# Two-layer transformer with three gated attention branches and convolutional feed-forward

A Trainium2 kernel in Tile, and a series of changes to it. Each change is traced through the code, then its result is given.

The kernel runs two layers over 256 rows of width 1024, held as four resident tiles `h[t][q]`. `Stream` loads the weights in chunks through four `raw` buffers. It splits each item into a high and a low part in one of 16 `hl` slots, and `take` and `free` walk these items in plan order. Projections are sums of three matmuls in PSUM, while generators in `Tasks` interleave normalisation, attention and activation work at each `T.tick()`. A modelled clock, the keys of `F` and the count `T.att` decide when a generator goes on; real ordering comes from the dependencies recorded per tile in the order of the code, so a reader has to be issued after its writer.

## The inputs

The reference program's inputs, by name, type and shape:

~~~text
x: float32 [1, 256, 1024]
positions: int32 [1, 256]
ln_in_g: float32 [1024]
ln_in_b: float32 [1024]
w_in: float32 [2, 1024, 4428]
b_f: float32 [2, 4]
kv_norm_g: float32 [2, 256]
w_ukv: float32 [2, 256, 256]
lam_qk: float32 [2, 4, 64]
diff_norm_g: float32 [2, 128]
w_gate: float32 [2, 1024, 3072]
w_br_a: float32 [2, 512, 1024]
w_br_b: float32 [2, 512, 1024]
w_br_c: float32 [2, 512, 1024]
w_out: float32 [2, 1024, 1024]
ln1_g: float32 [2, 1024]
ln1_b: float32 [2, 1024]
w_up: float32 [2, 1024, 5632]
conv_w: float32 [2, 3, 2816]
conv_b: float32 [2, 2816]
w_down: float32 [2, 2816, 1024]
ln2_g: float32 [2, 1024]
ln2_b: float32 [2, 1024]
~~~

## The kernel

This version passes the check below. Parts that the changes do not touch are left out, as marked.

~~~python
import math
from contextlib import ExitStack
import numpy as np
import concourse.bass as bass
import concourse.tile as tile
from concourse import mybir
from concourse._compat import with_exitstack
F32 = mybir.dt.float32
R32 = mybir.dt.float32r
BF16 = mybir.dt.bfloat16
I32 = mybir.dt.int32
AF = mybir.ActivationFunctionType
ALU = mybir.AluOpType
AX = mybir.AxisListType
P = 128
D = 1024
KD = D // P
S = 256
DEPTH = 2
TOPK = 64
LATENT = 256
D_FF = 2816
NPAIR = D_FF // 256
NFT = D_FF // P
ALPHA = (2 * DEPTH) ** 0.25
LN_EPS = 1e-5
RMS_EPS = 1e-6
OFF = dict(aq=0, ak=512, av=1024, af=1536, bq=1540, bc=2052, biq=2308, bik=2820,
           biw=2884, cq=2892, ck=3404, cv=3916)
NG1 = 332
MASKED = -1.0e38
PICKED = -3.0e38
PICK_T = -2.0e38
C_ID, C_TRI, C_M01, C_INVF, C_COL, C_BM, C_W = 0, 128, 256, 512, 528, 534, 538
HL_BUFS = 16
RAW_BUFS = 4
S4_BUFS = 9
S2_BUFS = 6
S1_BUFS = 7
SM_BUFS = 28
def const_array():
    c = np.zeros((P, C_W), np.float32)
    i = np.arange(P)
    c[:, C_ID:C_ID + P] = np.eye(P, dtype=np.float32)
    c[:, C_TRI:C_TRI + P] = (i[:, None] <= i[None, :])
    c[:, C_M01 + P:C_M01 + 2 * P] = (i[None, :] > i[:, None])
    c[:, C_INVF:C_INVF + 16] = (500000.0 ** (-np.arange(16) / 16.0)).astype(np.float32)[None]
    j = i % 4
    c[:, C_COL + 0] = j == 0
    c[:, C_COL + 1] = j == 1
    c[:, C_COL + 2] = j >= 2
    c[:, C_COL + 3] = j < 2
    c[:, C_COL + 4] = -1.0 * (j == 2)
    c[:, C_COL + 5] = -1.0 * (j == 3)
    for h in range(4):
        c[:, C_BM + h] = (i // 4) == h
    return c
def stream_plan():
    plan = []
    def add(n, kts, cols=512, k0=0):
        step = 2 if cols <= 512 else 1
        for k in range(k0, k0 + kts, step):
            plan.append((n, k, step, cols))
    add("bq", 8)
    add("g1", 8, NG1)
    for n in ("biq", "cq", "ck", "cv", "aq", "ak", "av"):
        add(n, 8)
    for b in (1, 0):
        for nh in range(2):
            add(f"gate{b}{nh}", 8)
            add(f"br{b}{nh}", 4)
    for nh in range(2):
        add(f"gate2{nh}", 8)
    for nh in range(2):
        add(f"br2{nh}", 4)
    for k0 in (0, 4):
        for nh in range(2):
            add(f"out{nh}", 4, 512, k0)
    downs = {j: [j - 1] for j in range(1, NPAIR)}
    downs[NPAIR - 2] = []
    downs[NPAIR - 1] = [NPAIR - 3, NPAIR - 2, NPAIR - 1]
    for j in range(NPAIR):
        add(f"up{j}", 8)
        for d in downs.get(j, []):
            add(f"down{d}", 2, 1024)
    return plan, downs
class Stream:
    def __init__(self, nc, ve, sc, clocks, flat, raw_pool, hl_pool, plan):
        self.nc, self.flat, self.raw_pool, self.hl_pool = nc, flat, raw_pool, hl_pool
        self.ve, self.sc, self.clocks = ve, sc, clocks
        self.hold = False
        self.dma_clk, self.free_at, self.split_at = 0.0, {}, {}
        self.chunks, self.items = [], []
        off = 0
        for (_, _, kts, cols) in plan:
            n = kts * cols
            c = len(self.chunks)
            self.chunks.append((off, n))
            off += P * n
            w = 512 if cols >= 512 else cols
            for q in range(n // w):
                self.items.append((c, q * w, w))
        self.raw, self.hl = {}, {}
        self.next_dma = self.next_split = self.used = self.freed = 0
    def dma(self):
        if self.next_dma < len(self.chunks):
            c = self.next_dma
            off, n = self.chunks[c]
            t = self.raw_pool.tile([P, 1024], F32, name=f"raw{c}", tag="raw")
            src = bass.AP(tensor=self.flat.tensor, offset=off, ap=[[n, P], [1, n]])
            self.nc.sync.dma_start(t[:, :n], src)
            self.dma_clk = max(self.dma_clk, self.split_at.get(c - RAW_BUFS, 0)) + 1600
            self.clocks.done[t.name] = self.dma_clk + 2000
            self.raw[c] = t
            self.next_dma += 1
    def split(self, lo=None):
        i = self.next_split
        if i >= len(self.items):
            return
        c, q, w = self.items[i]
        t = self.hl_pool.tile([P, 2, 512], R32, name=f"hl{i}", tag="hl")
        r = self.raw[c][:, q:q + w]
        clk = self.clocks.clk
        clk["ACT"] = max(clk["ACT"], self.free_at.get(i - HL_BUFS, 0))
        self.sc.activation(t[:, 0, :w], r, AF.Copy)
        (lo or self.ve).tensor_tensor(t[:, 1, :w], r, t[:, 0, :w].bitcast(F32), ALU.subtract)
        self.hl[i] = t
        self.next_split += 1
        if i + 1 == len(self.items) or self.items[i + 1][0] != c:
            del self.raw[c]
            self.split_at[c] = clk["DVE"]
            self.dma()
    def take(self):
        t = self.hl[self.used]
        self.used += 1
        return t
    def free(self, n=1):
        for _ in range(n):
            del self.hl[self.freed]
            self.free_at[self.freed] = self.clocks.clk["PE"]
            self.freed += 1
        self.refill(2 * n)
    def refill(self, most, lo=None):
        while not self.hold and most > 0 and self.next_split < self.freed + HL_BUFS and self.next_split < len(self.items):
            self.split(lo)
            most -= 1
class Clocks:
    def __init__(self):
        self.clk = dict(PE=0.0, DVE=0.0, ACT=0.0, POOL=0.0)
        self.done = {}
    def cost(self, eng, op, out, args):
        n = math.prod(out.shape[1:])
        if eng == "PE":
            if op == "transpose":
                return 110
            rate = {F32: 4, R32: 1, BF16: 1}[args[1].dtype] / 2.4
            return max(n * rate, 107 if args[1].dtype == R32 else 54)
        if op in ("tensor_reduce", "max", "match_replace", "bn_stats"):
            n = math.prod(args[1].shape[1:])
        if eng == "DVE":
            if op == "reciprocal":
                return 60 + 8 * n
# ... lines 163 to 166 left out
    def note(self, eng, op, args, kw):
        aps = [x for x in list(args) + list(kw.values()) if isinstance(x, bass.AP)]
        if not aps:
            return
        out = aps[0]
        outs = [out.name] + ([kw["accum_out"].name] if "accum_out" in kw else [])
        if op == "dma_start":
            self.done[out.name] = max(self.clk[eng], self.clk["PE"]) + 4000
            return
        start = max([self.clk[eng]] + [self.done.get(x.name, 0) for x in aps[1:]])
        self.clk[eng] = start + self.cost(eng, op, out, aps)
        for o in outs:
            self.done[o] = self.clk[eng] + 150
    def now(self, eng):
        return max(self.clk[eng], self.clk["PE"])
class Engine:
    def __init__(self, real, key, clocks):
        self.real, self.key, self.clocks = real, key, clocks
    def __getattr__(self, op):
        f = getattr(self.real, op)
        def call(*args, **kw):
            f(*args, **kw)
            self.clocks.note(self.key, op, args, kw)
        return call
class Tasks:
    def __init__(self, clocks):
        self.live = []
        self.att = 0
        self.clocks = clocks
    def add(self, g):
        self.live.append(g)
    def tick(self, idle=0):
        self.clocks.clk["PE"] += idle
        for g in list(self.live):
            try:
                next(g)
            except StopIteration:
                self.live.remove(g)
    def until(self, cond):
        n = 0
        while not cond():
            self.tick(300)
            n += 1
            assert n < 2000
def par(*gens):
    gens = list(gens)
    while gens:
        for g in list(gens):
            try:
                next(g)
            except StopIteration:
                gens.remove(g)
        if gens:
            yield
@with_exitstack
def tile_hybrid(ctx: ExitStack, tc: tile.TileContext, a: dict, out: bass.AP):
    nc = tc.nc
    clocks = Clocks()
    ve, sc = Engine(nc.vector, "DVE", clocks), Engine(nc.scalar, "ACT", clocks)
    pe, gp = Engine(nc.tensor, "PE", clocks), Engine(nc.gpsimd, "POOL", clocks)
    cpool = ctx.enter_context(tc.tile_pool(name="cpool", bufs=1))
    rawp = ctx.enter_context(tc.tile_pool(name="rawp", bufs=RAW_BUFS))
    hlp = ctx.enter_context(tc.tile_pool(name="hlp", bufs=HL_BUFS))
    hp = ctx.enter_context(tc.tile_pool(name="hp", bufs=1))
    op = ctx.enter_context(tc.tile_pool(name="op", bufs=3))
    s4 = ctx.enter_context(tc.tile_pool(name="s4", bufs=S4_BUFS))
    s2 = ctx.enter_context(tc.tile_pool(name="s2", bufs=S2_BUFS))
    s1 = ctx.enter_context(tc.tile_pool(name="s1", bufs=S1_BUFS))
    ss = ctx.enter_context(tc.tile_pool(name="ss", bufs=SM_BUFS))
    accp = ctx.enter_context(tc.tile_pool(name="accp", bufs=4, space=bass.MemoryType.PSUM))
    attp = ctx.enter_context(tc.tile_pool(name="attp", bufs=4, space=bass.MemoryType.PSUM))
    ctx.enter_context(tc.manual_schedule())
    T = Tasks(clocks)
    plan, downs = stream_plan()
    W = Stream(nc, ve, sc, clocks, a["w"], rawp, hlp, plan * DEPTH)
    uid = [0]
    def nm(s):
        uid[0] += 1
        return f"{s}_{uid[0]}"
    def acc():
        return accp.tile([P, 512], F32, name=nm("acc"), tag="acc")
    def att():
        while T.att >= 4:
            yield
        T.att += 1
        return attp.tile([P, 512], F32, name=nm("att"), tag="att")
    def att_free():
        T.att -= 1
    def t4(shape, dt=F32, n="t4"):
        return s4.tile(shape, dt, name=nm(n), tag="s4")
    def t2(shape, dt=F32, n="t2"):
        return s2.tile(shape, dt, name=nm(n), tag="s2")
    def small(shape, n="sm"):
        return ss.tile(shape, F32, name=nm(n), tag="sm")
    def t1(shape, n, dt=F32):
        return s1.tile(shape, dt, name=nm(n), tag="s1")
    def bc_load(t, src, n, off=0):
        gp.dma_start(t, bass.AP(tensor=src.tensor, offset=off, ap=[[0, P], [1, n]]))
    def ready(eng, *aps, slack=0):
        while any(clocks.done.get(x.name, 0) > clocks.now(eng) + slack for x in aps):
            yield
    def mm(o, l, r, start, stop=True):
        pe.matmul(o, l, r, start=start, stop=stop, skip_group_check=True)
    def mm3(o, lh, ll, rh, rl, start, stop):
        mm(o, lh, rh, start, False)
        mm(o, ll, rh, False, False)
        mm(o, lh, rl, False, stop)
    h = [[hp.tile([P, 512], F32, name=f"h{t}{q}") for q in range(2)] for t in range(2)]
    cst = cpool.tile([P, C_W], F32, name="cst")
    posi = cpool.tile([P, 2], I32, name="posi")
    xv = a["x"].rearrange("o (t p) d -> p (o t) d", p=P)
    for t in range(2):
        for q in range(2):
            nc.sync.dma_start(h[t][q], xv[:, t, 512 * q:512 * q + 512])
    sc.dma_start(posi, a["positions"].rearrange("o (t p) -> p (o t)", p=P))
    sc.dma_start(cst, a["cst"])
    for _ in range(RAW_BUFS):
        W.dma()
    lng = hp.tile([P, D], F32, name="lng0", tag="lng")
    lnb = hp.tile([P, D], F32, name="lnb0", tag="lnb")
    bc_load(lng, a["ln_in_g"], D)
    bc_load(lnb, a["ln_in_b"], D)
    bf = cpool.tile([P, DEPTH, 4], F32, name="bf")
    kvg = cpool.tile([P, DEPTH, LATENT], F32, name="kvg")
    lamq = t2([P, DEPTH, 256], n="lamq")
    nlam = cpool.tile([P, DEPTH], F32, name="nlam")
    dg = cpool.tile([P, DEPTH, P], F32, name="dg")
    convp = cpool.tile([P, DEPTH, NFT, 4], F32, name="convp")
    bc_load(bf, a["b_f"], DEPTH * 4)
    bc_load(kvg, a["kv_norm_g"], DEPTH * LATENT)
    bc_load(lamq, a["lam_qk"], DEPTH * 256)
    bc_load(dg, a["diff_norm_g"], DEPTH * P)
    gp.dma_start(convp, a["convp"])
    ident = cst[:, C_ID:C_ID + P]
    tri = cst[:, C_TRI:C_TRI + P]
    negid = cpool.tile([P, P], BF16, name="negid")
    m01 = cpool.tile([P, 256], BF16, name="m01")
    m38 = cpool.tile([P, 256], F32, name="m38")
    ones = cpool.tile([P, P], F32, name="ones")
    half_pi = cpool.tile([P, 1], F32, name="half_pi")
    mhalf = cpool.tile([P, 8], F32, name="mhalf")
    ve.memset(ones, 1.0)
    ve.memset(half_pi, math.pi / 2)
    ve.memset(mhalf, -0.5)
    ve.tensor_scalar(negid, ident, MASKED, None, ALU.mult)
    ve.tensor_copy(m01, cst[:, C_M01:C_M01 + 256])
    ve.tensor_scalar(m38, cst[:, C_M01:C_M01 + 256], MASKED, None, ALU.mult)
    posf = cpool.tile([P, 2], F32, name="posf")
    ang = cpool.tile([P, 2, 16], F32, name="ang")
    rn = cpool.tile([P, 2, 16], F32, name="rn")
    cc16 = cpool.tile([P, 2, 32], F32, name="cc16")
    sn16 = cpool.tile([P, 2, 32], F32, name="sn16")
    cc8 = cpool.tile([P, 2, 16], F32, name="cc8")
    sn8 = cpool.tile([P, 2, 16], F32, name="sn8")
    rope_tab = {16: (cc8, sn8), 32: (cc16, sn16)}
    def rotary_tables():
        ve.tensor_copy(posf, posi)
        for t in range(2):
            ve.tensor_scalar(ang[:, t, :], cst[:, C_INVF:C_INVF + 16], posf[:, t:t + 1], None, ALU.mult)
        ve.tensor_scalar(rn, ang, 1.0 / (2 * math.pi), 12582912.0, ALU.mult, ALU.add)
        ve.tensor_scalar(rn, rn, 12582912.0, None, ALU.subtract)
        c1 = 6.28125
        c2 = float(np.float32(np.float32((2 * math.pi - c1) * 2 ** 20).astype(np.int64) / 2.0 ** 20))
        c3 = float(np.float32(2 * math.pi - c1 - c2))
        for c in (c1, c2, c3):
            ve.scalar_tensor_tensor(ang, rn, -c, ang, ALU.mult, ALU.add)
        ve.tensor_scalar(ang, ang, 3.1415925, -3.1415925, ALU.min, ALU.max)
        sc.activation(sn16[:, :, 16:32], ang, AF.Sin)
        ve.scalar_tensor_tensor(ang, ang, -1.0, ang, ALU.mult, ALU.min)
        sc.activation(cc16[:, :, 0:16], ang, AF.Sin, bias=half_pi)
        ve.tensor_scalar(sn16[:, :, 0:16], sn16[:, :, 16:32], -1.0, None, ALU.mult)
        ve.tensor_copy(cc16[:, :, 16:32], cc16[:, :, 0:16])
        for q in range(2):
            ve.tensor_copy(cc8[:, :, 8 * q:8 * q + 8], cc16[:, :, 0:16:2])
            ve.tensor_copy(sn8[:, :, 8 * q:8 * q + 8], sn16[:, :, 16 * q:16 * q + 16:2])
    def lambdas():
        for l in range(DEPTH):
            lam_init = 0.8 - 0.6 * math.exp(-0.3 * l)
            lpr = t1([P, 2, 64], "lpr")
            lsum = small([P, 2], "lsum")
            lq = lamq[:, l, :].rearrange("p (a b c) -> p a b c", a=2, b=2)
            ve.tensor_tensor(lpr, lq[:, :, 0, :], lq[:, :, 1, :], ALU.mult)
            ve.tensor_reduce(lsum, lpr, AX.X, ALU.add)
            sc.activation(lsum, lsum, AF.Exp)
            ve.scalar_tensor_tensor(nlam[:, l:l + 1], lsum[:, 1:2], lam_init, lsum[:, 0:1],
                                    ALU.subtract, ALU.subtract)
            ve.tensor_scalar(dg[:, l, :], dg[:, l, :], 1.0 - lam_init, None, ALU.mult)
    def new_hT():
        return (hp.tile([P, KD, S], R32, name=nm("hTh"), tag="hTh"),
                hp.tile([P, KD, S], R32, name=nm("hTl"), tag="hTl"))
    def ln_half(tb, q, st, bank=None):
        hs = h[tb][q]
        if bank is not None:
            ve.scalar_tensor_tensor(hs, hs, ALPHA, bank, ALU.mult, ALU.add)
        ve.bn_stats(st[:, q, :], hs)
    def ln_apply(tb, st, g, b):
        mv = small([P, 2], "mv")
        ve.bn_aggr(mv, st)
        ve.tensor_scalar(mv[:, 1:2], mv[:, 1:2], LN_EPS, None, ALU.add)
        rs = small([P, 1], "rs")
        gp.tensor_tensor(rs, mv[:, 1:2], mhalf[:, :1], ALU.pow)
        y = h[tb]
        for q in range(2):
            ve.scalar_tensor_tensor(y[q], y[q], mv[:, 0:1], g[:, 512 * q:512 * q + 512], ALU.subtract, ALU.mult)
        for q in range(2):
            ve.scalar_tensor_tensor(y[q], y[q], rs, b[:, 512 * q:512 * q + 512], ALU.mult, ALU.add)
    def transpose4(dst, src, n=4):
        for i in range(n):
            pe.transpose(dst[:, i * P:(i + 1) * P], src[:, i * P:(i + 1) * P], ident)
    def split_out(hi, lo, src):
        sc.activation(hi, src, AF.Copy)
        ve.tensor_tensor(lo, src, hi.bitcast(F32), ALU.subtract)
    def ln_tail(tb, st, hT, g, b, flag):
        ln_apply(tb, st, g, b)
        for q in range(2):
            yield from ready("PE", h[tb][q])
            bk = yield from att()
            transpose4(bk, h[tb][q])
            split_out(hT[0][:, 4 * q:4 * q + 4, tb * P:(tb + 1) * P],
                      hT[1][:, 4 * q:4 * q + 4, tb * P:(tb + 1) * P],
                      bk.rearrange("p (k t) -> p k t", k=4))
            att_free()
        flag.add(tb)
    def unit_x(lhs, kts, ncols):
        bk = [acc(), acc()]
        for k in range(kts):
            w = W.take()
            for tb in range(2):
                lh, ll = lhs(k, tb)
                mm3(bk[tb][:, :ncols], lh, ll, w[:, 0, :ncols], w[:, 1, :ncols], k == 0, k == kts - 1)
                T.tick()
            W.free()
        return bk
    def unit_x_tbfirst(lhs, kts, ncols, ready=None):
        bk = [acc(), acc()]
        ws = [W.take() for _ in range(kts)]
        for tb in range(2):
            if ready:
                T.until(lambda: tb in ready)
            for k in range(kts):
                lh, ll = lhs(k, tb)
                mm3(bk[tb][:, :ncols], lh, ll, ws[k][:, 0, :ncols], ws[k][:, 1, :ncols], k == 0, k == kts - 1)
                if tb == 1:
                    W.free()
                T.tick()
        return bk
    def unit_w(hT, bks):
        for k in range(KD):
            w = W.take()
            for i in range(4):
                o = bks[i // 2][:, (i % 2) * 256:(i % 2) * 256 + 256]
                l = w[:, :, i * P:(i + 1) * P]
                first = k == 0 and i % 2 == 0
                mm(o, l[:, 0, :], hT[0][:, k, :], first, False)
                mm(o, l[:, 1, :], hT[0][:, k, :], False, False)
                mm(o, l[:, 0, :], hT[1][:, k, :], False, k == KD - 1)
                if i % 2:
                    T.tick()
            W.free()
    def rope(s, H, rot):
        cc, sn = rope_tab[rot]
        hf = rot // 2
        x = s.rearrange("p t (h d) -> p t h d", h=H)
        u = t1([P, 2, H, rot], "ru")
        v = t1([P, 2, H, rot], "rv")
        def b(tab):
            return tab.unsqueeze(2).broadcast_to([P, 2, H, tab.shape[-1]])
        ve.tensor_tensor(u, x[:, :, :, 0:rot], b(cc), ALU.mult)
        ve.tensor_tensor(v[:, :, :, 0:hf], x[:, :, :, hf:rot], b(sn[:, :, 0:hf]), ALU.mult)
        ve.tensor_tensor(v[:, :, :, hf:rot], x[:, :, :, 0:hf], b(sn[:, :, hf:rot]), ALU.mult)
        ve.tensor_tensor(x[:, :, :, 0:rot], u, v, ALU.add)
    def layer(l, hT, hflag):
        F = {}
        wu = t2([P, 2, 256], n="wu")
        gp.dma_start(wu, a["w_ukv"][l])
        lhs = lambda k, tb: (hT[0][:, k, tb * P:(tb + 1) * P], hT[1][:, k, tb * P:(tb + 1) * P])
        def evac(bk, ncols=512):
            s = t4([P, 2, ncols])
            for tb in range(2):
                sc.activation(s[:, tb, :], bk[tb][:, :ncols], AF.Copy)
            return s
        def task_g1(g1):
            ssq = small([P, 2], "ssq")
            junk = t2([P, LATENT])
            for tb in range(2):
                sc.activation(junk, g1[:, tb, :LATENT], AF.Square, accum_out=ssq[:, tb:tb + 1])
            ve.tensor_scalar(ssq, ssq, 1.0 / LATENT, RMS_EPS, ALU.mult, ALU.add)
            rr = small([P, 2], "rr")
            gp.tensor_tensor(rr, ssq, mhalf[:, :2], ALU.pow)
            ki = g1[:, :, 256:320]
            rope(ki, 1, 16)
# ... lines 458 to 540 left out
            vb = cpool.tile([P, 2, P], F32, name=nm("vb"), tag="vb")
# ... lines 542 to 548 left out
            kbT = cpool.tile([P, 256], F32, name=nm("kbT"), tag="kbT")
            sc.activation(kbT, bk[:, 0:256], AF.Copy)
            att_free()
            F["kbT"] = kbT
        def task_rope_T(s, H, rot, scale, key):
            yield from ready("DVE", s)
            rope(s, H, rot)
            yield from ready("PE", s)
            o = t4([P, 4, 256])
            def job(tb):
                bk = yield from att()
                transpose4(bk, s[:, tb, :])
                yield from ready("ACT", bk)
                sc.activation(o[:, :, tb * P:(tb + 1) * P], bk.rearrange("p (k t) -> p k t", k=4),
                              AF.Copy, scale=scale)
                att_free()
            yield from par(job(0), job(1))
            F[key] = o
        def need(*keys):
            while any(k not in F for k in keys):
                yield
            for k in keys:
                yield from ready("PE", *(F[k] if isinstance(F[k], tuple) else (F[k],)))
        def task_index():
# ... lines 573 to 602 left out
            sb0 = cpool.tile([P, P], BF16, name=nm("sb0"), tag="sb0")
            sb1 = cpool.tile([P, 256], BF16, name=nm("sb1"), tag="sb1")
            ve.scalar_tensor_tensor(sb0, s0, PICK_T, m01[:, P:256], ALU.is_gt, ALU.add)
            ve.scalar_tensor_tensor(sb1, s1, PICK_T, m01, ALU.is_gt, ALU.add)
            F["sel"] = (sb0, sb1)
        def softmax4(emit, p0, p1, rinv, norm=True):
            def job(qb, ms):
                kw = P * (qb + 1)
# ... lines 611 to 629 left out
        def emit_causal(bk, qb, nmap):
            if qb == 0:
                mm(bk.rearrange("p (n k) -> p n k", n=4), negid,
                   m01[:, P:256].unsqueeze(1).broadcast_to([P, 4, P]), True)
            else:
                v = bk.rearrange("p (n k) -> p n k", n=2)
                mm(v[:, :, P:256], negid, m01[:, P:256].unsqueeze(1).broadcast_to([P, 2, P]), True)
        def transpose_p(p0, p1, q0, q1):
            def job(src, dst, eng):
                bk = yield from att()
                for m in range(4):
                    pe.transpose(bk[:, m * P:(m + 1) * P], src[:, m, :], ident)
                yield from ready("ACT" if eng == 0 else "DVE", bk)
                v = bk.rearrange("p (m t) -> p m t", m=4)
                if eng == 0:
                    sc.activation(dst, v, AF.Copy)
                else:
                    ve.tensor_copy(dst, v)
                att_free()
            yield from par(job(p0, q0[:, :, 0:P], 0), job(p1[:, :, 0:P], q0[:, :, P:256], 1),
                           job(p1[:, :, P:256], q1, 0))
        def pv(q0, q1, vals, key):
            oT = op.tile([P, 2, 4, 256], R32, name=nm("oT"), tag="oT")
            def job(m0):
                bk = yield from att()
                for n in range(2):
                    m = m0 + n
                    mm(bk[:, n * 256:n * 256 + 256], vals(0, m), q0[:, m, :], n == 0)
                    mm(bk[:, n * 256 + P:n * 256 + 256], vals(1, m), q1[:, m, :], False)
                yield from ready("ACT", bk)
                split_out(oT[:, 0, m0:m0 + 2, :], oT[:, 1, m0:m0 + 2, :],
                          bk.rearrange("p (n t) -> p n t", n=2))
                att_free()
            yield from par(job(0), job(2))
            F[key] = oT
        def task_B():
            yield from need("sel", "qbT", "kbT", "vb")
            qbT, kbT, vb, sel = F["qbT"], F["kbT"], F["vb"], F["sel"]
            def emit(bk, qb, ms):
                kw = P * (qb + 1)
                mm(bk.rearrange("p (n k) -> p n k", n=len(ms)), negid,
                   sel[qb].unsqueeze(1).broadcast_to([P, len(ms), kw]), True)
                for n, m in enumerate(ms):
                    mm(bk[:, n * kw:(n + 1) * kw], qbT[:, m, qb * P:(qb + 1) * P], kbT[:, 0:kw], False)
            yield from attend(emit, lambda kb, m: vb[:, kb, :], "oB")
        def attend(emit, vals, key):
            p0 = t2([P, 4, P], n="p0")
            p1 = t4([P, 4, 256], n="p1")
            rinv = small([P, 2, 4], "rinv")
            yield from softmax4(emit, p0, p1, rinv)
            yield from ready("PE", p0, p1)
            q0 = t4([P, 4, 256], n="q0")
            q1 = t2([P, 4, P], n="q1")
            yield from transpose_p(p0, p1, q0, q1)
            yield from ready("PE", q0, q1)
            yield from pv(q0, q1, vals, key)
        def task_A():
            yield from need("qaT", "kaT", "av", "aug")
            qaT, kaT, av = F["qaT"], F["kaT"], F["av"]
            augL, augR = F["aug"]
            def emit(bk, qb, ms):
                kw = P * (qb + 1)
                emit_causal(bk, qb, len(ms))
                mm(bk.rearrange("p (n k) -> p n k", n=len(ms)), augL[:, qb * P:(qb + 1) * P],
                   augR[:, ms[0]:ms[0] + len(ms), 0:kw], False)
                for n, m in enumerate(ms):
                    mm(bk[:, n * kw:(n + 1) * kw], qaT[:, m, qb * P:(qb + 1) * P], kaT[:, m, 0:kw], False)
            yield from attend(emit, lambda kb, m: av[:, kb, m * P:(m + 1) * P], "oA")
        def task_C():
# ... lines 699 to 703 left out
                def emit(bk, qb, ms):
                    kw = P * (qb + 1)
                    emit_causal(bk, qb, len(ms))
                    for n, m in enumerate(ms):
                        mm(bk[:, n * kw:(n + 1) * kw],
                           qcT[64 * c:64 * c + 64, m, qb * P:(qb + 1) * P],
                           kcT[64 * c:64 * c + 64, m, 0:kw], False)
# ... lines 711 to 747 left out
            oT = op.tile([P, 2, 4, 256], R32, name=nm("oT"), tag="oT")
            def job2(qb):
                bk = yield from att()
                transpose4(bk, oc[:, qb, :])
                yield from ready("ACT", bk)
                split_out(oT[:, 0, :, qb * P:(qb + 1) * P], oT[:, 1, :, qb * P:(qb + 1) * P],
                          bk.rearrange("p (n t) -> p n t", n=4))
                att_free()
# ... lines 756 to 782 left out
        lng = hp.tile([P, D], F32, name=nm("lng"), tag="lng")
        lnb = hp.tile([P, D], F32, name=nm("lnb"), tag="lnb")
# ... lines 785 to 787 left out
        def gate():
            bk = unit_x(lhs, KD, 512)
            g = t4([P, 2, 512], n="gs")
            for tb in range(2):
                sc.activation(g[:, tb, :], bk[tb], AF.Sigmoid)
            return g
        def branch(key):
            T.until(lambda: key in F)
            oT = F[key]
            return unit_x(lambda k, tb: (oT[:, 0, k, tb * P:(tb + 1) * P], oT[:, 1, k, tb * P:(tb + 1) * P]),
                          4, 512)
        for key in ("oB", "oA"):
            for nh in range(2):
                g = gate()
                bk = branch(key)
                if key == "oB":
                    mrg[nh] = t4([P, 2, 512], n="mrg")
                    for tb in range(2):
                        ve.tensor_tensor(mrg[nh][:, tb, :], g[:, tb, :], bk[tb], ALU.mult)
                else:
                    for tb in range(2):
                        ve.tensor_tensor(g[:, tb, :], g[:, tb, :], bk[tb], ALU.mult)
                    gp.tensor_tensor(mrg[nh], mrg[nh], g, ALU.add)
        gc = [gate(), gate()]
        mT = [None, None]
        def task_merge(nh, bk):
            m = mrg[nh]
            mT[nh] = op.tile([P, 2, 4, 256], R32, name=nm("mT"), tag="oT")
# ... lines 816 to 818 left out
            for tb in range(2):
                yield from ready("PE", m)
                b2 = yield from att()
                transpose4(b2, m[:, tb, :])
# ... lines 823 to 827 left out
        for nh in range(2):
            bk = branch("oC")
            T.add(task_merge(nh, bk))
        ob = [[acc(), acc()], [acc(), acc()]]
        T.until(lambda: "mT0" in F)
        for nh in range(2):
            for k in range(4):
                w = W.take()
                for tb in range(2):
                    ts = slice(tb * P, (tb + 1) * P)
                    mm3(ob[nh][tb], mT[0][:, 0, k, ts], mT[0][:, 1, k, ts], w[:, 0, :], w[:, 1, :], k == 0, False)
                    T.tick()
                W.free()
        T.until(lambda: "mT1" in F)
        ws = [[W.take() for k in range(4)] for nh in range(2)]
        hT1, flag1 = new_hT(), set()
        for tb in range(2):
            ts = slice(tb * P, (tb + 1) * P)
            st = small([P, 2, 6], "bst")
            for nh in range(2):
                for k in range(4):
                    w = ws[nh][k]
                    mm3(ob[nh][tb], mT[1][:, 0, k, ts], mT[1][:, 1, k, ts], w[:, 0, :], w[:, 1, :], False, k == 3)
                    if tb:
                        W.free()
                    T.tick()
                ln_half(tb, nh, st, ob[nh][tb])
            T.add(ln_tail(tb, st, hT1, lng, lnb, flag1))
        acts = {}
        def get_att():
            g = att()
            while True:
                try:
                    next(g)
                except StopIteration as e:
                    return e.value
                T.tick()
        ws = [W.take() for _ in range(KD)]
        us = []
        for tb in range(2):
            T.until(lambda: tb in flag1)
            bk = acc()
            for k in range(KD):
                ts = slice(tb * P, (tb + 1) * P)
                mm3(bk, hT1[0][:, k, ts], hT1[1][:, k, ts], ws[k][:, 0, :], ws[k][:, 1, :], k == 0, k == KD - 1)
                if tb:
                    W.free()
                T.tick()
            u = t2([P, 512], n="up0")
            sc.activation(u, bk, AF.Copy)
            us.append(u)
        lng = hp.tile([P, D], F32, name=nm("lng"), tag="lng")
        lnb = hp.tile([P, D], F32, name=nm("lnb"), tag="lnb")
        bc_load(lng, a["ln2_g"], D, l * D)
        bc_load(lnb, a["ln2_b"], D, l * D)
        def task_act(j, G, V):
            yield from ready("ACT", G)
            c = t2([P, 2, 256], n="cv")
            cw = lambda f, i: convp[:, l, 2 * j + f, i:i + 1]
            for f in range(2):
                g = G[:, f * 256:f * 256 + 256]
                sc.activation(c[:, f, :], g, AF.Identity, bias=cw(f, 3), scale=cw(f, 2))
            for f in range(2):
                g = G[:, f * 256:f * 256 + 256]
# ... lines 892 to 898 left out
            yield from ready("ACT", c)
            t = t4([P, 2, 2, 256], R32, n="act")
            sc.activation(t[:, 0], c, AF.Copy)
            ve.tensor_tensor(t[:, 1], c, t[:, 0].bitcast(F32), ALU.subtract)
            acts[j] = t
        def task_first():
            G = yield from att()
            V = yield from att()
            for tb in range(2):
                yield from ready("PE", us[tb])
                for i in range(4):
                    o = (G if i < 2 else V)[:, (i % 2) * 256 + tb * P:(i % 2) * 256 + tb * P + P]
                    pe.transpose(o, us[tb][:, i * P:(i + 1) * P], ident)
            yield from task_act(0, G, V)
        dacc = None
        for j in range(NPAIR):
            if j == 0:
                T.add(task_first())
                continue
            G, V = get_att(), get_att()
            unit_w(hT1, [G, V])
            T.add(task_act(j, G, V))
            if j in downs and downs[j] and dacc is None:
                dacc = [[acc(), acc()], [acc(), acc()]]
            last = j == NPAIR - 1
            for d in downs.get(j, []):
                if last and d >= NPAIR - 2:
                    continue
                T.until(lambda: d in acts)
                for f in range(2):
                    for nh in range(2):
                        w = W.take()
                        for tb in range(2):
                            ts = slice(tb * P, (tb + 1) * P)
                            mm3(dacc[nh][tb], acts[d][:, 0, f, ts], acts[d][:, 1, f, ts], w[:, 0, :], w[:, 1, :],
                                d == 0 and f == 0, False)
                            T.tick()
                        W.free()
        ws = {(d, f, nh): W.take() for d in (NPAIR - 2, NPAIR - 1) for f in range(2) for nh in range(2)}
        hT2, flag2 = new_hT(), set()
        for tb in range(2):
            ts = slice(tb * P, (tb + 1) * P)
            st = small([P, 2, 6], "bst")
            for nh in range(2):
                for d in (NPAIR - 2, NPAIR - 1):
                    T.until(lambda: d in acts)
                    for f in range(2):
                        w = ws[d, f, nh]
                        mm3(dacc[nh][tb], acts[d][:, 0, f, ts], acts[d][:, 1, f, ts], w[:, 0, :], w[:, 1, :],
                            False, d == NPAIR - 1 and f == 1)
                        if tb:
                            W.free()
                        T.tick()
                ln_half(tb, nh, st, dacc[nh][tb])
            if l < DEPTH - 1:
                T.add(ln_tail(tb, st, hT2, lng, lnb, flag2))
            else:
                ln_apply(tb, st, lng, lnb)
                for q in range(2):
                    (nc.sync, sc)[q].dma_start(out[0, tb * P:(tb + 1) * P, 512 * q:512 * q + 512],
                                               h[tb][q])
        return hT2, flag2
    hT, hflag = new_hT(), set()
    for tb in range(2):
        st = small([P, 2, 6], "bst")
        for q in range(2):
            ln_half(tb, q, st)
        T.add(ln_tail(tb, st, hT, lng, lnb, hflag))
        T.tick()
        W.refill(4, gp)
    T.until(lambda: len(hflag) == 2)
    W.refill(HL_BUFS)
    rotary_tables()
    lambdas()
    for l in range(DEPTH):
        hT, hflag = layer(l, hT, hflag)
        while T.live:
            if l < DEPTH - 1 and len(hflag) < 2:
                break
            T.tick()
def lay_out(inp):
    plan, _ = stream_plan()
    parts = []
    for l in range(DEPTH):
        w_in = inp["w_in"][l]
        mats = {n: w_in[:, OFF[n]:OFF[n] + 512] for n in ("biq", "bq", "cq", "ck", "cv", "aq", "ak", "av")}
        mats["g1"] = np.concatenate([w_in[:, OFF["bc"]:OFF["bc"] + 256], w_in[:, OFF["bik"]:OFF["bik"] + 64],
                                     w_in[:, OFF["biw"]:OFF["biw"] + 8], w_in[:, OFF["af"]:OFF["af"] + 4]], axis=1)
        for nh in range(2):
            for b, n in enumerate(("w_br_a", "w_br_b", "w_br_c")):
                mats[f"gate{b}{nh}"] = inp["w_gate"][l][:, b * D + nh * 512:b * D + nh * 512 + 512]
                mats[f"br{b}{nh}"] = inp[n][l][:, nh * 512:nh * 512 + 512]
            mats[f"out{nh}"] = inp["w_out"][l][:, nh * 512:nh * 512 + 512]
        for j in range(NPAIR):
            mats[f"up{j}"] = np.concatenate([inp["w_up"][l][:, 256 * j:256 * j + 256],
                                             inp["w_up"][l][:, D_FF + 256 * j:D_FF + 256 * j + 256]], axis=1)
            mats[f"down{j}"] = inp["w_down"][l][256 * j:256 * j + 256, :]
        for (n, k0, kts, cols) in plan:
            m = mats[n][k0 * P:(k0 + kts) * P, :].reshape(kts, P, cols)
            parts.append(m.transpose(1, 0, 2).reshape(-1))
    return np.concatenate(parts)
def kernel(**inputs):
    import concourse.bacc as _bacc
    import concourse.tile as _tile
    from concourse.bass_utils import run_bass_kernel_spmd as _run
    inp = {k: np.asarray(v) for k, v in inputs.items()}
    arrays = {n: np.ascontiguousarray(inp[n]) for n in
              ("x", "positions", "ln_in_g", "ln_in_b", "b_f", "kv_norm_g", "lam_qk", "diff_norm_g",
               "ln1_g", "ln1_b", "ln2_g", "ln2_b")}
    arrays["w"] = lay_out(inp)
    arrays["w_ukv"] = np.ascontiguousarray(
        inp["w_ukv"].reshape(DEPTH, 2, P, 256).transpose(0, 2, 1, 3))
    conv = np.concatenate([inp["conv_w"], inp["conv_b"][:, None, :]], axis=1)
    arrays["convp"] = np.ascontiguousarray(conv.reshape(DEPTH, 4, NFT, P).transpose(3, 0, 2, 1))
    arrays["cst"] = const_array()
    nc = _bacc.Bacc("TRN2", target_bir_lowering=False, num_devices=1)
    aps = {n: nc.dram_tensor(f"in_{n}_dram", v.shape, mybir.dt.from_np(v.dtype), kind="ExternalInput").ap()
           for n, v in arrays.items()}
    out = nc.dram_tensor("out_0_dram", (1, S, D), F32, kind="ExternalOutput").ap()
    with _tile.TileContext(nc) as tc:
        tile_hybrid(tc, aps, out)
    r = _run(nc, [{f"in_{n}_dram": v for n, v in arrays.items()}], core_ids=[0])
    return r.results[0]["out_0_dram"]
~~~

## The check

Each version is built for the chip and then run in the instruction-level simulator with its race detector on. The run must end, and the outputs must be finite and agree with the reference within bounds. A version can fail by a data race (a PSUM bank conflict among them), a semaphore race, a deadlock, NaN or inf, wrong values, a read of memory that it has not written, or a refusal by the build. The simulator fills memory that was never written with NaN and refuses most reads of bytes that still belong to an earlier tile. Tile gives a tile its slot at its first write; tiles of one tag take their slots in the order in which the code first writes them, while other ready work may be reordered; a deadlock over slots is found when the kernel is built.

## Change 1, to the kernel above

~~~diff
--- before.py
+++ after.py
@@ -277,9 +277,9 @@
     xv = a["x"].rearrange("o (t p) d -> p (o t) d", p=P)
     for t in range(2):
         for q in range(2):
-            nc.sync.dma_start(h[t][q], xv[:, t, 512 * q:512 * q + 512])
+            (nc.sync, sc)[q].dma_start(h[t][q], xv[:, t, 512 * q:512 * q + 512])
+    sc.dma_start(cst, a["cst"])
     sc.dma_start(posi, a["positions"].rearrange("o (t p) -> p (o t)", p=P))
-    sc.dma_start(cst, a["cst"])
     for _ in range(RAW_BUFS):
         W.dma()
     lng = hp.tile([P, D], F32, name="lng0", tag="lng")
@@ -292,11 +292,12 @@
     nlam = cpool.tile([P, DEPTH], F32, name="nlam")
     dg = cpool.tile([P, DEPTH, P], F32, name="dg")
     convp = cpool.tile([P, DEPTH, NFT, 4], F32, name="convp")
-    bc_load(bf, a["b_f"], DEPTH * 4)
-    bc_load(kvg, a["kv_norm_g"], DEPTH * LATENT)
-    bc_load(lamq, a["lam_qk"], DEPTH * 256)
-    bc_load(dg, a["diff_norm_g"], DEPTH * P)
-    gp.dma_start(convp, a["convp"])
+    def small_loads():
+        bc_load(bf, a["b_f"], DEPTH * 4)
+        bc_load(kvg, a["kv_norm_g"], DEPTH * LATENT)
+        bc_load(lamq, a["lam_qk"], DEPTH * 256)
+        bc_load(dg, a["diff_norm_g"], DEPTH * P)
+        gp.dma_start(convp, a["convp"])
     ident = cst[:, C_ID:C_ID + P]
     tri = cst[:, C_TRI:C_TRI + P]
     negid = cpool.tile([P, P], BF16, name="negid")
@@ -308,9 +309,15 @@
     ve.memset(ones, 1.0)
     ve.memset(half_pi, math.pi / 2)
     ve.memset(mhalf, -0.5)
-    ve.tensor_scalar(negid, ident, MASKED, None, ALU.mult)
-    ve.tensor_copy(m01, cst[:, C_M01:C_M01 + 256])
-    ve.tensor_scalar(m38, cst[:, C_M01:C_M01 + 256], MASKED, None, ALU.mult)
+    wz = cpool.tile([P, 256], BF16, name="wz")
+    ve.memset(wz, 0.0)
+    wb = accp.tile([P, 512], F32, name="wb", tag="acc")
+    for i in range(24):
+        mm(wb[:, 0:256], wz[:, 0:P], wz, True)
+    def masks():
+        ve.tensor_scalar(negid, ident, MASKED, None, ALU.mult)
+        ve.tensor_copy(m01, cst[:, C_M01:C_M01 + 256])
+        ve.tensor_scalar(m38, cst[:, C_M01:C_M01 + 256], MASKED, None, ALU.mult)
     posf = cpool.tile([P, 2], F32, name="posf")
     ang = cpool.tile([P, 2, 16], F32, name="ang")
     rn = cpool.tile([P, 2, 16], F32, name="rn")
@@ -359,17 +366,25 @@
         if bank is not None:
             ve.scalar_tensor_tensor(hs, hs, ALPHA, bank, ALU.mult, ALU.add)
         ve.bn_stats(st[:, q, :], hs)
-    def ln_apply(tb, st, g, b):
+    def ln_apply(tb, st, g, b, on_dve=True):
         mv = small([P, 2], "mv")
         ve.bn_aggr(mv, st)
         ve.tensor_scalar(mv[:, 1:2], mv[:, 1:2], LN_EPS, None, ALU.add)
         rs = small([P, 1], "rs")
         gp.tensor_tensor(rs, mv[:, 1:2], mhalf[:, :1], ALU.pow)
-        y = h[tb]
+        if on_dve:
+            for q in range(2):
+                y, gq, bq = h[tb][q], g[:, 512 * q:512 * q + 512], b[:, 512 * q:512 * q + 512]
+                ve.scalar_tensor_tensor(y, y, mv[:, 0:1], gq, ALU.subtract, ALU.mult)
+                ve.scalar_tensor_tensor(y, y, rs, bq, ALU.mult, ALU.add)
+            return
+        nmr = small([P, 1], "nmr")
+        ve.scalar_tensor_tensor(nmr, mv[:, 0:1], -1.0, rs, ALU.mult, ALU.mult)
         for q in range(2):
-            ve.scalar_tensor_tensor(y[q], y[q], mv[:, 0:1], g[:, 512 * q:512 * q + 512], ALU.subtract, ALU.mult)
-        for q in range(2):
-            ve.scalar_tensor_tensor(y[q], y[q], rs, b[:, 512 * q:512 * q + 512], ALU.mult, ALU.add)
+            y, gq, bq = h[tb][q], g[:, 512 * q:512 * q + 512], b[:, 512 * q:512 * q + 512]
+            sc.activation(y, y, AF.Identity, bias=nmr, scale=rs)
+            gp.tensor_tensor(y, y, gq, ALU.mult)
+            gp.tensor_tensor(y, y, bq, ALU.add)
     def transpose4(dst, src, n=4):
         for i in range(n):
             pe.transpose(dst[:, i * P:(i + 1) * P], src[:, i * P:(i + 1) * P], ident)
@@ -840,6 +855,7 @@
                 W.free()
         T.until(lambda: "mT1" in F)
         ws = [[W.take() for k in range(4)] for nh in range(2)]
+        W.hold = True
         hT1, flag1 = new_hT(), set()
         for tb in range(2):
             ts = slice(tb * P, (tb + 1) * P)
@@ -853,6 +869,8 @@
                     T.tick()
                 ln_half(tb, nh, st, ob[nh][tb])
             T.add(ln_tail(tb, st, hT1, lng, lnb, flag1))
+        T.tick()
+        W.hold = False
         acts = {}
         def get_att():
             g = att()
@@ -935,6 +953,7 @@
                             T.tick()
                         W.free()
         ws = {(d, f, nh): W.take() for d in (NPAIR - 2, NPAIR - 1) for f in range(2) for nh in range(2)}
+        W.hold = True
         hT2, flag2 = new_hT(), set()
         for tb in range(2):
             ts = slice(tb * P, (tb + 1) * P)
@@ -953,10 +972,12 @@
             if l < DEPTH - 1:
                 T.add(ln_tail(tb, st, hT2, lng, lnb, flag2))
             else:
-                ln_apply(tb, st, lng, lnb)
+                ln_apply(tb, st, lng, lnb, tb == 1)
                 for q in range(2):
                     (nc.sync, sc)[q].dma_start(out[0, tb * P:(tb + 1) * P, 512 * q:512 * q + 512],
                                                h[tb][q])
+        T.tick()
+        W.hold = False
         return hT2, flag2
     hT, hflag = new_hT(), set()
     for tb in range(2):
@@ -965,9 +986,9 @@
             ln_half(tb, q, st)
         T.add(ln_tail(tb, st, hT, lng, lnb, hflag))
         T.tick()
-        W.refill(4, gp)
-    T.until(lambda: len(hflag) == 2)
-    W.refill(HL_BUFS)
+    W.refill(HL_BUFS, gp)
+    small_loads()
+    masks()
     rotary_tables()
     lambdas()
     for l in range(DEPTH):
~~~

The change spreads the input loads over two queues, defers `small_loads` and `masks`, adds warm-up matmuls, gives `ln_apply` an ACT/Pool path, brackets two phases with `W.hold`, and drops the `T.until` on `hflag`. Two things are to be checked: whether every `W.take` after a held phase finds its item already split, and whether `unit_x_tbfirst` reads `hT` only after `ln_tail` has written that half.

While `hold` is false and items remain, the `refill(2)` of each `free()` brings `next_split` up to `freed + 16` and then keeps it there. At either `W.hold = True` eight items have been taken and not freed, so eight split items are left, except at the end of the last layer, where no item remains. The eight `W.free()` calls under the hold split nothing. The next takes are the eight of `up0`, or the eight of `bq` in the following layer, and all of them are in `W.hl`. This place holds.

At the start, `ln_apply` reads `lng`, whose `done` entry is 4000, so the entry of `h[0][0]` lies above 4000. The PE clock holds 24 × 256 / 2.4 = 2560 on top of four short memsets, and `T.tick()` adds 0. Both `ln_tail` generators therefore stop at `yield from ready("PE", h[tb][q])`, with `hflag` empty and `hT` unwritten.

Nothing before `layer` waits for them any more. In `unit_x_tbfirst` the test is `if ready:`, and an empty set is false, so `T.until(lambda: tb in ready)` is skipped. The `mm3` for `tb` 0, `k` 0 reads `hT[0][:, 0, 0:128]` ahead of the `split_out` that first writes it. No earlier write exists to wait for.

Verdict: it reads memory that it has not written, or goes out of bounds.

Result: the version read memory that it had not written, or went out of bounds.

~~~text
RuntimeError: Attempt to read data for sbuf tensor hTh_2_163 (id: 38) accessed memory that's uninitialized
~~~

## Change 2, to the kernel above

This one passes the check and is taken as given; a later change starts from it.

~~~diff
--- before.py
+++ after.py
@@ -277,9 +277,9 @@
     xv = a["x"].rearrange("o (t p) d -> p (o t) d", p=P)
     for t in range(2):
         for q in range(2):
-            nc.sync.dma_start(h[t][q], xv[:, t, 512 * q:512 * q + 512])
+            (nc.sync, sc)[q].dma_start(h[t][q], xv[:, t, 512 * q:512 * q + 512])
+    sc.dma_start(cst, a["cst"])
     sc.dma_start(posi, a["positions"].rearrange("o (t p) -> p (o t)", p=P))
-    sc.dma_start(cst, a["cst"])
     for _ in range(RAW_BUFS):
         W.dma()
     lng = hp.tile([P, D], F32, name="lng0", tag="lng")
~~~

## Change 3, on top of change 2

~~~diff
--- before.py
+++ after.py
@@ -292,11 +292,12 @@
     nlam = cpool.tile([P, DEPTH], F32, name="nlam")
     dg = cpool.tile([P, DEPTH, P], F32, name="dg")
     convp = cpool.tile([P, DEPTH, NFT, 4], F32, name="convp")
-    bc_load(bf, a["b_f"], DEPTH * 4)
-    bc_load(kvg, a["kv_norm_g"], DEPTH * LATENT)
-    bc_load(lamq, a["lam_qk"], DEPTH * 256)
-    bc_load(dg, a["diff_norm_g"], DEPTH * P)
-    gp.dma_start(convp, a["convp"])
+    def small_loads():
+        bc_load(bf, a["b_f"], DEPTH * 4)
+        bc_load(kvg, a["kv_norm_g"], DEPTH * LATENT)
+        bc_load(lamq, a["lam_qk"], DEPTH * 256)
+        bc_load(dg, a["diff_norm_g"], DEPTH * P)
+        gp.dma_start(convp, a["convp"])
     ident = cst[:, C_ID:C_ID + P]
     tri = cst[:, C_TRI:C_TRI + P]
     negid = cpool.tile([P, P], BF16, name="negid")
@@ -308,9 +309,15 @@
     ve.memset(ones, 1.0)
     ve.memset(half_pi, math.pi / 2)
     ve.memset(mhalf, -0.5)
-    ve.tensor_scalar(negid, ident, MASKED, None, ALU.mult)
-    ve.tensor_copy(m01, cst[:, C_M01:C_M01 + 256])
-    ve.tensor_scalar(m38, cst[:, C_M01:C_M01 + 256], MASKED, None, ALU.mult)
+    wz = cpool.tile([P, 256], BF16, name="wz")
+    ve.memset(wz, 0.0)
+    wb = accp.tile([P, 512], F32, name="wb", tag="acc")
+    for i in range(24):
+        mm(wb[:, 0:256], wz[:, 0:P], wz, True)
+    def masks():
+        ve.tensor_scalar(negid, ident, MASKED, None, ALU.mult)
+        ve.tensor_copy(m01, cst[:, C_M01:C_M01 + 256])
+        ve.tensor_scalar(m38, cst[:, C_M01:C_M01 + 256], MASKED, None, ALU.mult)
     posf = cpool.tile([P, 2], F32, name="posf")
     ang = cpool.tile([P, 2, 16], F32, name="ang")
     rn = cpool.tile([P, 2, 16], F32, name="rn")
@@ -359,17 +366,25 @@
         if bank is not None:
             ve.scalar_tensor_tensor(hs, hs, ALPHA, bank, ALU.mult, ALU.add)
         ve.bn_stats(st[:, q, :], hs)
-    def ln_apply(tb, st, g, b):
+    def ln_apply(tb, st, g, b, on_dve=True):
         mv = small([P, 2], "mv")
         ve.bn_aggr(mv, st)
         ve.tensor_scalar(mv[:, 1:2], mv[:, 1:2], LN_EPS, None, ALU.add)
         rs = small([P, 1], "rs")
         gp.tensor_tensor(rs, mv[:, 1:2], mhalf[:, :1], ALU.pow)
-        y = h[tb]
+        if on_dve:
+            for q in range(2):
+                y, gq, bq = h[tb][q], g[:, 512 * q:512 * q + 512], b[:, 512 * q:512 * q + 512]
+                ve.scalar_tensor_tensor(y, y, mv[:, 0:1], gq, ALU.subtract, ALU.mult)
+                ve.scalar_tensor_tensor(y, y, rs, bq, ALU.mult, ALU.add)
+            return
+        nmr = small([P, 1], "nmr")
+        ve.scalar_tensor_tensor(nmr, mv[:, 0:1], -1.0, rs, ALU.mult, ALU.mult)
         for q in range(2):
-            ve.scalar_tensor_tensor(y[q], y[q], mv[:, 0:1], g[:, 512 * q:512 * q + 512], ALU.subtract, ALU.mult)
-        for q in range(2):
-            ve.scalar_tensor_tensor(y[q], y[q], rs, b[:, 512 * q:512 * q + 512], ALU.mult, ALU.add)
+            y, gq, bq = h[tb][q], g[:, 512 * q:512 * q + 512], b[:, 512 * q:512 * q + 512]
+            sc.activation(y, y, AF.Identity, bias=nmr, scale=rs)
+            gp.tensor_tensor(y, y, gq, ALU.mult)
+            gp.tensor_tensor(y, y, bq, ALU.add)
     def transpose4(dst, src, n=4):
         for i in range(n):
             pe.transpose(dst[:, i * P:(i + 1) * P], src[:, i * P:(i + 1) * P], ident)
@@ -401,7 +416,7 @@
         bk = [acc(), acc()]
         ws = [W.take() for _ in range(kts)]
         for tb in range(2):
-            if ready:
+            if ready is not None:
                 T.until(lambda: tb in ready)
             for k in range(kts):
                 lh, ll = lhs(k, tb)
@@ -935,6 +950,7 @@
                             T.tick()
                         W.free()
         ws = {(d, f, nh): W.take() for d in (NPAIR - 2, NPAIR - 1) for f in range(2) for nh in range(2)}
+        W.hold = True
         hT2, flag2 = new_hT(), set()
         for tb in range(2):
             ts = slice(tb * P, (tb + 1) * P)
@@ -953,10 +969,12 @@
             if l < DEPTH - 1:
                 T.add(ln_tail(tb, st, hT2, lng, lnb, flag2))
             else:
-                ln_apply(tb, st, lng, lnb)
+                ln_apply(tb, st, lng, lnb, tb == 1)
                 for q in range(2):
                     (nc.sync, sc)[q].dma_start(out[0, tb * P:(tb + 1) * P, 512 * q:512 * q + 512],
                                                h[tb][q])
+        T.tick()
+        W.hold = False
         return hT2, flag2
     hT, hflag = new_hT(), set()
     for tb in range(2):
@@ -965,9 +983,9 @@
             ln_half(tb, q, st)
         T.add(ln_tail(tb, st, hT, lng, lnb, hflag))
         T.tick()
-        W.refill(4, gp)
-    T.until(lambda: len(hflag) == 2)
-    W.refill(HL_BUFS)
+    W.refill(HL_BUFS, gp)
+    small_loads()
+    masks()
     rotary_tables()
     lambdas()
     for l in range(DEPTH):
~~~

The change defers `small_loads` and `masks`, adds warm-up matmuls into `wb`, gives `ln_apply` an ACT/Pool path, holds the stream at each layer's end, and replaces the start's `T.until` by an `is not None` test. Two things are to be checked: whether `unit_x_tbfirst` waits for each half of `hT` while `hflag` is empty, and whether `W.take` finds split items after the hold.

At the entry to `layer`, the generators of both `ln_tail` calls are in `T.live` and `hflag` may be empty. An empty set is not `None`, so a `unit_x_tbfirst` call that gets `hflag` as `ready` runs `T.until(lambda: tb in ready)` for `tb` 0 and again for 1. Each pass adds 300 to the PE clock and steps the generators. `flag.add(tb)` is the last line of `ln_tail`, after `split_out` has been issued for both values of `q`. The `mm3` calls of that half are therefore issued after all its writes, and the recorded dependency makes them wait.

Before the hold in the first layer, each `free()` advances `freed` by 1 and `refill(2)` restores `next_split` to `freed + 16`. The dictionary `ws` takes 8 items; the 8 frees under the hold split none. That leaves 8 split items not yet taken, exactly those of the next layer's `bq`. In the last layer no item remains to be split.

`small_loads()` and `masks()` stand before `rotary_tables()`, `lambdas()` and the layer loop, so `lamq`, `bf`, `negid` and `m01` are written ahead of their readers.

Verdict: it passes the check.

Result: the version passed the check.

## Change 4, on top of change 3

~~~diff
--- before.py
+++ after.py
@@ -372,19 +372,11 @@
         ve.tensor_scalar(mv[:, 1:2], mv[:, 1:2], LN_EPS, None, ALU.add)
         rs = small([P, 1], "rs")
         gp.tensor_tensor(rs, mv[:, 1:2], mhalf[:, :1], ALU.pow)
-        if on_dve:
-            for q in range(2):
-                y, gq, bq = h[tb][q], g[:, 512 * q:512 * q + 512], b[:, 512 * q:512 * q + 512]
-                ve.scalar_tensor_tensor(y, y, mv[:, 0:1], gq, ALU.subtract, ALU.mult)
-                ve.scalar_tensor_tensor(y, y, rs, bq, ALU.mult, ALU.add)
-            return
-        nmr = small([P, 1], "nmr")
-        ve.scalar_tensor_tensor(nmr, mv[:, 0:1], -1.0, rs, ALU.mult, ALU.mult)
+        y = h[tb]
         for q in range(2):
-            y, gq, bq = h[tb][q], g[:, 512 * q:512 * q + 512], b[:, 512 * q:512 * q + 512]
-            sc.activation(y, y, AF.Identity, bias=nmr, scale=rs)
-            gp.tensor_tensor(y, y, gq, ALU.mult)
-            gp.tensor_tensor(y, y, bq, ALU.add)
+            ve.scalar_tensor_tensor(y[q], y[q], mv[:, 0:1], g[:, 512 * q:512 * q + 512], ALU.subtract, ALU.mult)
+        for q in range(2):
+            ve.scalar_tensor_tensor(y[q], y[q], rs, b[:, 512 * q:512 * q + 512], ALU.mult, ALU.add)
     def transpose4(dst, src, n=4):
         for i in range(n):
             pe.transpose(dst[:, i * P:(i + 1) * P], src[:, i * P:(i + 1) * P], ident)
@@ -855,6 +847,7 @@
                 W.free()
         T.until(lambda: "mT1" in F)
         ws = [[W.take() for k in range(4)] for nh in range(2)]
+        W.hold = True
         hT1, flag1 = new_hT(), set()
         for tb in range(2):
             ts = slice(tb * P, (tb + 1) * P)
@@ -868,6 +861,8 @@
                     T.tick()
                 ln_half(tb, nh, st, ob[nh][tb])
             T.add(ln_tail(tb, st, hT1, lng, lnb, flag1))
+        T.tick()
+        W.hold = False
         acts = {}
         def get_att():
             g = att()
~~~

The change returns `ln_apply` to one VectorE path with two loops over the halves, leaving `on_dve` unused, and sets `W.hold` from the `mT1` takes until one tick after the second `ln_tail` is added. Two things are to be checked: whether the eight `W.take` calls after that hold find items already in `W.hl`, and whether `ln_apply` completes both halves of `h[tb]` before their readers.

Once the stream is full again after a hold, each `W.free()` with `hold` false leaves `next_split` at `freed + 16` while items last. The takes after `T.until(lambda: "mT1" in F)` remove 8 items, so 8 split ones remain. Under the hold the second half frees 8 and splits 0; now `freed` equals `used` and `next_split` is `used + 8`. The list `ws = [W.take() for _ in range(KD)]` asks for 8, the items of `up0`, and all are in `W.hl`. Its own 8 frees come with the hold off and may split 2 each, 16 in all, which brings `next_split` back to `freed + 16`.

In `ln_apply` the first loop writes `y[0]` and `y[1]` and the second rewrites both with `rs` and `b`. The Trainium skill's page "VectorE: DVE Perf Modes" says that the DRAIN does not make a same-engine read after a write safe, while a semaphore does; the recorded dependency on `y[q]` supplies it. All four instructions are issued before `ln_apply` returns. The transposes in `ln_tail` and the two output stores from `h[tb][q]` to `out` stand after that call, so they wait for the second write. The argument `tb == 1` still binds to `on_dve`.

Verdict: it passes the check.

Result: the version passed the check.

## Change 5, on top of change 3

~~~diff
--- before.py
+++ after.py
@@ -38,6 +38,8 @@
 S2_BUFS = 6
 S1_BUFS = 7
 SM_BUFS = 28
+LOW = 4
+BEHIND = 2000.0
 def const_array():
     c = np.zeros((P, C_W), np.float32)
     i = np.arange(P)
@@ -131,6 +133,8 @@
             self.split_at[c] = clk["DVE"]
             self.dma()
     def take(self):
+        while self.next_split <= self.used:
+            self.split()
         t = self.hl[self.used]
         self.used += 1
         return t
@@ -139,11 +143,13 @@
             del self.hl[self.freed]
             self.free_at[self.freed] = self.clocks.clk["PE"]
             self.freed += 1
-        self.refill(2 * n)
-    def refill(self, most, lo=None):
-        while not self.hold and most > 0 and self.next_split < self.freed + HL_BUFS and self.next_split < len(self.items):
+    def refill(self, lo=None):
+        if self.next_split >= min(self.freed + HL_BUFS, len(self.items)):
+            return
+        clk = self.clocks.clk
+        reserve = self.next_split - self.used
+        if lo or reserve < LOW or (not self.hold and clk["DVE"] < clk["PE"] + BEHIND):
             self.split(lo)
-            most -= 1
 class Clocks:
     def __init__(self):
         self.clk = dict(PE=0.0, DVE=0.0, ACT=0.0, POOL=0.0)
@@ -189,8 +195,9 @@
             self.clocks.note(self.key, op, args, kw)
         return call
 class Tasks:
-    def __init__(self, clocks):
+    def __init__(self, clocks, stream):
         self.live = []
+        self.stream = stream
         self.att = 0
         self.clocks = clocks
     def add(self, g):
@@ -202,6 +209,7 @@
                 next(g)
             except StopIteration:
                 self.live.remove(g)
+        self.stream.refill()
     def until(self, cond):
         n = 0
         while not cond():
@@ -236,9 +244,9 @@
     accp = ctx.enter_context(tc.tile_pool(name="accp", bufs=4, space=bass.MemoryType.PSUM))
     attp = ctx.enter_context(tc.tile_pool(name="attp", bufs=4, space=bass.MemoryType.PSUM))
     ctx.enter_context(tc.manual_schedule())
-    T = Tasks(clocks)
     plan, downs = stream_plan()
     W = Stream(nc, ve, sc, clocks, a["w"], rawp, hlp, plan * DEPTH)
+    T = Tasks(clocks, W)
     uid = [0]
     def nm(s):
         uid[0] += 1
@@ -275,17 +283,18 @@
     cst = cpool.tile([P, C_W], F32, name="cst")
     posi = cpool.tile([P, 2], I32, name="posi")
     xv = a["x"].rearrange("o (t p) d -> p (o t) d", p=P)
+    lnr = [t4([1, D], n="lnr") for _ in range(2)]
+    for t, n in zip(lnr, ("ln_in_g", "ln_in_b")):
+        nc.sync.dma_start(t, a[n].rearrange("(o d) -> o d", o=1))
     for t in range(2):
         for q in range(2):
-            (nc.sync, sc)[q].dma_start(h[t][q], xv[:, t, 512 * q:512 * q + 512])
+            nc.sync.dma_start(h[t][q], xv[:, t, 512 * q:512 * q + 512])
     sc.dma_start(cst, a["cst"])
     sc.dma_start(posi, a["positions"].rearrange("o (t p) -> p (o t)", p=P))
     for _ in range(RAW_BUFS):
         W.dma()
     lng = hp.tile([P, D], F32, name="lng0", tag="lng")
     lnb = hp.tile([P, D], F32, name="lnb0", tag="lnb")
-    bc_load(lng, a["ln_in_g"], D)
-    bc_load(lnb, a["ln_in_b"], D)
     bf = cpool.tile([P, DEPTH, 4], F32, name="bf")
     kvg = cpool.tile([P, DEPTH, LATENT], F32, name="kvg")
     lamq = t2([P, DEPTH, 256], n="lamq")
@@ -312,8 +321,13 @@
     wz = cpool.tile([P, 256], BF16, name="wz")
     ve.memset(wz, 0.0)
     wb = accp.tile([P, 512], F32, name="wb", tag="acc")
-    for i in range(24):
+    for i in range(14):
         mm(wb[:, 0:256], wz[:, 0:P], wz, True)
+    for i, dst in enumerate((lng, lnb)):
+        for q in range(2):
+            gb = accp.tile([P, 512], F32, name=nm("gb"), tag="acc")
+            mm(gb, ones[0:1, :], lnr[i][:, 512 * q:512 * q + 512], True)
+            sc.activation(dst[:, 512 * q:512 * q + 512], gb, AF.Copy)
     def masks():
         ve.tensor_scalar(negid, ident, MASKED, None, ALU.mult)
         ve.tensor_copy(m01, cst[:, C_M01:C_M01 + 256])
@@ -414,11 +428,13 @@
         return bk
     def unit_x_tbfirst(lhs, kts, ncols, ready=None):
         bk = [acc(), acc()]
-        ws = [W.take() for _ in range(kts)]
+        ws = []
         for tb in range(2):
             if ready is not None:
                 T.until(lambda: tb in ready)
             for k in range(kts):
+                if tb == 0:
+                    ws.append(W.take())
                 lh, ll = lhs(k, tb)
                 mm3(bk[tb][:, :ncols], lh, ll, ws[k][:, 0, :ncols], ws[k][:, 1, :ncols], k == 0, k == kts - 1)
                 if tb == 1:
@@ -855,6 +871,7 @@
                 W.free()
         T.until(lambda: "mT1" in F)
         ws = [[W.take() for k in range(4)] for nh in range(2)]
+        W.hold = True
         hT1, flag1 = new_hT(), set()
         for tb in range(2):
             ts = slice(tb * P, (tb + 1) * P)
@@ -950,7 +967,6 @@
                             T.tick()
                         W.free()
         ws = {(d, f, nh): W.take() for d in (NPAIR - 2, NPAIR - 1) for f in range(2) for nh in range(2)}
-        W.hold = True
         hT2, flag2 = new_hT(), set()
         for tb in range(2):
             ts = slice(tb * P, (tb + 1) * P)
@@ -977,17 +993,25 @@
         W.hold = False
         return hT2, flag2
     hT, hflag = new_hT(), set()
+    W.hold = True
     for tb in range(2):
         st = small([P, 2, 6], "bst")
         for q in range(2):
             ln_half(tb, q, st)
         T.add(ln_tail(tb, st, hT, lng, lnb, hflag))
         T.tick()
-    W.refill(HL_BUFS, gp)
+        if tb == 0:
+            for _ in range(3):
+                W.refill(gp)
+    W.hold = False
     small_loads()
-    masks()
-    rotary_tables()
-    lambdas()
+    def task_tables():
+        while len(hflag) < 2:
+            yield
+        masks()
+        rotary_tables()
+        lambdas()
+    T.add(task_tables())
     for l in range(DEPTH):
         hT, hflag = layer(l, hT, hflag)
         while T.live:
~~~

The change splits weights on demand in `take` and once per tick in `refill`, broadcasts `lnr` into `lng` and `lnb` by matmul, and moves the masks and tables into `task_tables`. Two things are to be checked: whether `take` and `refill` split only into `hl` slots whose earlier item has been freed, and whether `task_tables` writes `negid`, `m01` and the rope tables before their first readers.

`take` splits only while `next_split <= used`, so it splits item `used`, which needs one of the 16 slots. The printed code holds at most 8 items taken and not freed: eight in `unit_x_tbfirst`, in the `mT1` list, in the `up0` list, and in the last `ws`. At any `take`, `freed` is thus no less than `used - 7`, and each `free()` stands behind the last matmuls of one more item, so at most 7 of the 16 slots are still needed. `refill` returns once `next_split` reaches `freed + HL_BUFS`, which gives the same guarantee. A held stream cannot starve, since `take` splits what it needs.

`task_tables` stands behind both `ln_tail` generators in `T.live`, and `tick` steps them in that order. The tick that completes `hflag` also runs `masks()`, `rotary_tables()` and `lambdas()`. The `unit_x_tbfirst` call that gets `hflag` as `ready` needs `1 in ready` before its second half and ticks after each `k`, so the tables are issued before it returns. `rope` works on projection results, and the mask matmuls stand in tasks that first wait for such results by `need`, so both come later.

`lng` and `lnb` are filled by `ones[0:1, :]` matmuls and ACT copies issued before the first `ln_apply`.

Verdict: it passes the check.

Result: the version passed the check.

## Change 6, on top of change 3

~~~diff
--- before.py
+++ after.py
@@ -277,9 +277,9 @@
     xv = a["x"].rearrange("o (t p) d -> p (o t) d", p=P)
     for t in range(2):
         for q in range(2):
-            (nc.sync, sc)[q].dma_start(h[t][q], xv[:, t, 512 * q:512 * q + 512])
+            nc.sync.dma_start(h[t][q], xv[:, t, 512 * q:512 * q + 512])
+    sc.dma_start(posi, a["positions"].rearrange("o (t p) -> p (o t)", p=P))
     sc.dma_start(cst, a["cst"])
-    sc.dma_start(posi, a["positions"].rearrange("o (t p) -> p (o t)", p=P))
     for _ in range(RAW_BUFS):
         W.dma()
     lng = hp.tile([P, D], F32, name="lng0", tag="lng")
@@ -855,6 +855,7 @@
                 W.free()
         T.until(lambda: "mT1" in F)
         ws = [[W.take() for k in range(4)] for nh in range(2)]
+        W.hold = True
         hT1, flag1 = new_hT(), set()
         for tb in range(2):
             ts = slice(tb * P, (tb + 1) * P)
@@ -868,6 +869,8 @@
                     T.tick()
                 ln_half(tb, nh, st, ob[nh][tb])
             T.add(ln_tail(tb, st, hT1, lng, lnb, flag1))
+        T.tick()
+        W.hold = False
         acts = {}
         def get_att():
             g = att()
~~~

The change returns all loads of `h` to `nc.sync`, loads `posi` before `cst`, and sets `W.hold` from the `mT1` takes until one tick after the second `ln_tail` is added. Two things are to be checked: whether readers of `h`, `cst` and `posi` wait for their loads in the new order, and whether the next eight `W.take` calls find items split before the hold.

The four tiles of `h` are loaded by `nc.sync.dma_start`, and `posi` and then `cst` by `sc.dma_start`. All six tiles are separate, and `bn_stats`, the `ident` transposes and `ve.tensor_copy(posf, posi)` come later in the code, so each has a recorded dependency on its own load. The Trainium skill's page "DMA: Bandwidth & Descriptors" states that completion is not FIFO per issuing engine; the waits go by completion of the tile's own load, so the new order is harmless. `nc.sync` is not wrapped, hence `done` has no entry for `h` until `ln_apply` leaves one, and that entry is a finite clock which the 300 per pass of `T.until` overtakes.

Before the added hold `next_split` equals `freed + 16`. The `mT1` list takes 8 items, and 8 frees follow with `refill` blocked, leaving `next_split` at `used + 8`. The following `ws = [W.take() for _ in range(KD)]` uses exactly those 8. Its 8 frees then allow 16 splits, so the stream is full again well before the hold at the layer's end.

Verdict: it passes the check.

Result: the version passed the check.
